# A change to a kernel

A Trainium2 kernel in raw Bass. Each change is traced through the code before it is run; then its result is given, and at the end why.

## The inputs

From the reference program:

~~~python
D_MODEL = 1024
BATCH = 1
SEQ = 2048
DEPTH = 1
DEC_BATCH = 8
DEC_SEQ = 4
PAST_LEN = 8192
PAGE_SIZE = 128
HEAD_DIM = 64
D_SB = D_MODEL // 2
H_SB = D_SB // HEAD_DIM
CH_MLP = 128
D_MLP = D_MODEL - D_SB
G_MLP = D_MLP // CH_MLP
D_MIX = D_SB + D_MLP
D_IN = 3 * D_SB + 2 * D_MLP
CHUNK = 128
Q_BLOCK = 128
D_FF = 2816
CONV_W = 3
N_MOD = 6
SB_BIAS_INIT = -8.0
EPS = 1e-6
kernel_name = 'hymba_style_stickbreak_gmlp_convffn_step'
_drawn_inputs = setup_inputs
def setup_inputs(seed: int = 0) -> dict:
    key = jax.random.key(seed)
    ks = jax.random.split(key, 24)
    n_pages = PAST_LEN // PAGE_SIZE
    n_used = DEC_BATCH * n_pages
    n_pool = n_used + (n_used + 3) // 4
    nrm = jax.random.normal
    f32 = jnp.float32
    return {
        'x_prompt': nrm(ks[0], (BATCH, SEQ, D_MODEL), f32),
        'x_sample': nrm(ks[1], (DEC_BATCH, DEC_SEQ, D_MODEL), f32),
        'c_prompt': nrm(ks[2], (BATCH, D_MODEL), f32),
        'c_sample': nrm(ks[3], (DEC_BATCH, D_MODEL), f32),
        'cache_k': nrm(ks[4], (DEPTH, n_pool, PAGE_SIZE, H_SB, HEAD_DIM), f32),
        'cache_v': nrm(ks[5], (DEPTH, n_pool, PAGE_SIZE, H_SB, HEAD_DIM), f32),
        'state_conv': nrm(ks[6], (DEPTH, DEC_BATCH, CONV_W - 1, 2 * D_FF), f32),
        'page_table': jax.random.permutation(ks[7], n_pool)[:n_used].reshape(DEC_BATCH, n_pages).astype(jnp.int32),
        'norm1_g': 1.0 + 0.02 * nrm(ks[8], (DEPTH, D_MODEL), f32),
        'norm2_g': 1.0 + 0.02 * nrm(ks[9], (DEPTH, D_MODEL), f32),
        'w_ada': 0.5 * D_MODEL ** -0.5 * nrm(ks[10], (DEPTH, D_MODEL, N_MOD * D_MODEL), f32),
        'b_ada': 0.02 * nrm(ks[11], (DEPTH, N_MOD * D_MODEL), f32),
        'w_in': D_MODEL ** -0.5 * nrm(ks[12], (DEPTH, D_MODEL, D_IN), f32),
        'q_norm_g': 1.0 + 0.02 * nrm(ks[13], (DEPTH, HEAD_DIM), f32),
        'k_norm_g': 1.0 + 0.02 * nrm(ks[14], (DEPTH, HEAD_DIM), f32),
        'sb_bias': SB_BIAS_INIT + 0.5 * nrm(ks[23], (DEPTH, H_SB), f32),
        'v_norm_g': 1.0 + 0.02 * nrm(ks[15], (DEPTH, G_MLP, CH_MLP), f32),
        'w_s': CHUNK ** -0.5 * nrm(ks[16], (DEPTH, G_MLP, CHUNK, CHUNK), f32),
        'b_s': 1.0 + 0.1 * nrm(ks[17], (DEPTH, G_MLP, CHUNK), f32),
        'w_out': D_MIX ** -0.5 * nrm(ks[18], (DEPTH, D_MIX, D_MODEL), f32),
        'w_up': D_MODEL ** -0.5 * nrm(ks[19], (DEPTH, D_MODEL, 2 * D_FF), f32),
        'conv_w': CONV_W ** -0.5 * nrm(ks[20], (DEPTH, CONV_W, 2 * D_FF), f32),
        'conv_b': 0.02 * nrm(ks[21], (DEPTH, 2 * D_FF), f32),
        'w_down': D_FF ** -0.5 * nrm(ks[22], (DEPTH, D_FF, D_MODEL), f32),
    }
def setup_inputs(seed=0):
    import zlib
    import numpy as np
    out = dict(_drawn_inputs(seed))
    spreads = {}
    factors = {'cache_k': 8.0,
     'cache_v': 8.0,
     'norm1_g': 2.974,
     'norm2_g': 8.318,
     'q_norm_g': 8.0,
     'k_norm_g': 7.886,
     'sb_bias': 4.58,
     'v_norm_g': 8.252,
     'b_s': 3.68,
     'conv_b': 8.0}
    for name, (base, spread) in spreads.items():
        noise = np.random.default_rng([zlib.crc32(name.encode()), seed]).standard_normal(out[name].shape)
        drawn = base * np.exp(spread * noise) if base else spread * noise
        out[name] = __import__('jax').numpy.asarray(drawn.astype(out[name].dtype))
    for name, factor in factors.items():
        out[name] = (out[name] * factor).astype(out[name].dtype)
    return out
~~~

## The kernel

This version passes the check below. Parts that the changes do not touch are left out, as marked.

~~~python
import concourse.bass as bass
from concourse import mybir
from contextlib import ExitStack
F32 = mybir.dt.float32
BF16 = mybir.dt.bfloat16
I32 = mybir.dt.int32
ALU = mybir.AluOpType
ACT = mybir.ActivationFunctionType
AX = mybir.AxisListType
P = 128
D = 1024
KT = D // P
SEQ = 2048
NSEQ, TS = 8, 4
S = NSEQ * TS
H, HD = 8, 64
# ... lines 17 to 21 left out
FT = DFF // P
NPAGE = 64
CT = 512
NCH = SEQ // CT
# ... lines 26 to 187 left out
                dve.scalar_tensor_tensor(k["gain"][:, w, :, :], scale, 1.0, gain, ALU.add, ALU.mult)
# ... lines 189 to 194 left out
        "gain": sb("gain", [P, 2, KT, 9]), "mod": sb("mod", [P, 48, 9]), "ones": sb("ones", [P, P]),
        "vecT": sb("vecT", [P, 240]),
        "bias": sb("bias", [P, 2, H]), "bias_s": sb("bias_s", [P, 2]), "pt": sb("pt", [1, NSEQ * NPAGE], I32),
        "eps": sb("eps", [P, 1]),
# ... lines 199 to 207 left out
def project_in(nc, sem, a, k, nxt, dr, out):
    with ExitStack() as ctx:
        def sb(name, shape, dt=F32):
            return ctx.enter_context(nc.sbuf_tensor("in_" + name, shape, dt))
# ... lines 212 to 216 left out
        root, rstd = sb("root", [P, TT]), sb("rstd", [P, TT])
# ... lines 218 to 228 left out
        squared, rooted, scaled = sem("x_squared"), sem("x_rooted"), sem("rstd_ready")
# ... lines 230 to 232 left out
        read = {n: sem("proj_read_" + n) for n in "qkugv"}
# ... lines 234 to 435 left out
        def _(dve):
# ... lines 437 to 443 left out
            def body(c, R, nt, W, following=None):
# ... lines 445 to 449 left out
                        dve.tensor_scalar(hT[:, kt, :], pT[:, 0, :], k["gain"][:, 0, kt, 0:1], k["mod"][:, kt, 0:1],
                                          ALU.mult, ALU.add).then_inc(hT_dve, 1)
# ... lines 452 to 462 left out
                for m, (kind, t) in enumerate(order):
# ... lines 464 to 467 left out
                    if kind in "qk":
# ... lines 469 to 482 left out
                        ins = dve.tensor_tensor(dst.rearrange("p (h e) -> p h e", e=HD), bank.rearrange("p (h e) -> p h e", e=HD),
# ... lines 484 to 546 left out
KC = 512
NQ = SEQ // P
LAG = 3
RS = 6
PAIRS = 2
# ... lines 552 to 562 left out
def attend_prompt(nc, sem, a, k, dr, out):
# ... lines 564 to 571 left out
    def span(s):
        p, n, i, lo, hi = steps[s]
        at = row_end(n) - (i + 1) * P
# ... lines 575 to 579 left out
    with ExitStack() as ctx:
        def sb(name, shape, dt=F32):
            return ctx.enter_context(nc.sbuf_tensor("at_" + name, shape, dt))
# ... lines 583 to 588 left out
        bias = sb("bias", [P, 2, 2 * PAIRS])
        pZ = ctx.enter_context(nc.psum_tensor("at_pZ", [P, 2, 2, KC], F32))
# ... lines 591 to 669 left out
        def _(act):
# ... lines 671 to 673 left out
            with act.Fori(0, TURNS) as it:
                for s in range(NS + LAG + 1):
                    if s < NS:
# ... lines 677 to 682 left out
                        for into, sign, scale, ready in ((go, 1, -QK_SCALE, go_ready), (stop, 0, QK_SCALE, stop_ready)):
                            for e in range(2):
                                ins = act.activation(into[:, s % RS, e, c:KC], pZ[:, s % 2, e, c:KC], ACT.Sigmoid, scale=scale,
                                                     bias=bias[:, sign, 2 * p + e:2 * p + e + 1])
# ... lines 687 to 712 left out
                dve.tensor_scalar(bias[:], k["bias"][:, :, bass.ds(2 * PAIRS * it, 2 * PAIRS)], 1.0, None, ALU.mult).then_inc(bias_ready, 1)
# ... lines 714 to 741 left out
SG = NSEQ // 2
PG = 2
# ... lines 744 to 748 left out
class SampleAttention:
# ... lines 750 to 767 left out
        self.summed, self.sums_out, self.sumT_done = sem("s_summed"), sem("s_sums_out"), sem("s_sumT_done")
# ... lines 769 to 772 left out
    def sp_inputs(self, sp):
        cols = lambda t: self.dr[t][0:DSB, SEQ:SEQ + S].rearrange("(r p) q -> p r q", p=P)
# ... lines 775 to 777 left out
    def sp_pages(self, sp, N, of_keys, j):
        m, g = N // 2, N % 2
        table = "cache_k" if of_keys else "cache_v"
        for sl in range(SG):
            at = (SG * g + sl) * NPAGE + NPAGE - PG + j - PG * m
# ... lines 783 to 866 left out
    def dve_new(self, dve):
# ... lines 868 to 872 left out
        for hp in range(HP):
            for e in range(2):
                r, at = slice(HD * e, HD * e + HD), TS * (2 * hp + e)
                ins = dve.tensor_copy(self.q[r, :, hp, at:at + TS], self.qraw[r, hp, :].rearrange("p (b s) -> p b s", s=TS))
        ins.then_inc(self.q_ready, 1)
        for g in range(2):
            self.dve_weights(dve, g, g, ZC - TS)
            dve.tensor_copy(self.left[:, g, 0:1], self.left[:, g, ZC - TS:ZC - TS + 1]).then_inc(self.carried, 1)
            dve.wait_ge(self.wT_done, g + 1)
            self.dve_move(dve, slice(0, TS), 1, g)
    def dve_weights(self, dve, Z, g, c0):
# ... lines 884 to 886 left out
        dve.tensor_tensor_scan(back(left, c0, ZC), back(self.go, c0, ZC), back(self.go, c0, ZC), left[:, ZC:ZC + 1],
                               ALU.mult, ALU.bypass).then_inc(self.left_ready, 1)
        dve.wait_ge(self.left_ready, Z + 1)
        dve.wait_ge(self.stop_ready, Z + 1)
        dve.tensor_tensor(self.stop[:, c0:ZC], self.stop[:, c0:ZC], left[:, c0 + 1:ZC + 1], ALU.mult).then_inc(self.w_ready, 1)
# ... lines 892 to 902 left out
    def dve_sum(self, dve):
        dve.wait_ge(self.summed, 1)
        for g in range(2):
            dve.tensor_copy(self.sums[:, g, :], self.pO[g][:]).then_inc(self.sums_out, 1)
    def dve_end(self, dve):
        for g in range(2):
            dve.wait_ge(self.sumT_done, g + 1)
            for hp in range(HP):
                for e in range(2):
                    r, at = slice(HD * e, HD * e + HD), TS * (2 * hp + e)
                    src = self.pZ[g][r, hp * P:(hp + 1) * P].rearrange("p (b c) -> p b c", b=SG)[:, :, at:at + TS]
                    ins = dve.tensor_copy(self.o[r, hp, SG * g:SG * g + SG, :], src)
            ins.then_inc(self.o_ready, 1)
# ... lines 916 to 932 left out
HT = 16
CW = CT + S
OUT, UP, DOWN = "out", "up", "down"
HALVES = KT // 2
def unit_order():
    units = [(OUT, p, 0) for p in range(HALVES)]
    after = {f: [(DOWN, f - 10, 0)] for f in range(10, 14)}
# ... lines 940 to 943 left out
UNIT = unit_order()
NU = len(UNIT)
AT_UNIT = {unit: j for j, unit in enumerate(UNIT)}
PLAIN = {j: n for n, j in enumerate(j for j, unit in enumerate(UNIT) if unit[0] != UP)}
def depth(j):
    kind, _, g = UNIT[j]
    return min(KT, FT - KT * g) // 2 if kind == DOWN else HALVES
# ... lines 951 to 961 stand in the diff
NPROD = len(PRODUCTS)
PROD_AT = {jp: n + 1 for n, jp in enumerate(PRODUCTS)}
TAKEN = [(j, p) for j, p in PRODUCTS if UNIT[j][0] == UP and p in (1, 4, 6, 5)]
ADDED = [jp for jp in PRODUCTS if jp not in TAKEN]
TAKE_AT = {jp: n + 1 for n, jp in enumerate(TAKEN)}
# ... lines 967 to 972 stand in the diff
        return j - RING, False
    return max(u for u in range(NU) if u % RING == j), True
# ... lines 975 to 1000 stand in the diff
    plan, spent, placed = [], 0.0, 0
    for event, cost in events:
        plan.append(event)
        spent += cost
        while placed < len(pieces) and placed < len(pieces) * spent / total - 1e-6:
            plan.append(("sa",) + pieces[placed])
            placed += 1
        if event == ("mul", close, 2):
# ... lines 1009 to 1015 left out
def finish_layer(nc, sem, a, k, dr, out, sa):
    with ExitStack() as ctx:
        sb = lambda name, shape, dt=F32: ctx.enter_context(nc.sbuf_tensor("ff_" + name, shape, dt))
        w = sb("w", [P, RING, 2 * D])
        act_in = sb("act_in", [P, KT, CW])
        diff = {kind: sb("diff_" + kind, [P, 3, HALVES, CW // 2]) for kind in (UP, DOWN)}
        sums = sb("sums", [P, 2, 3, D // 2])
        x = sb("x", [P, KT, CW])
        hidden = sb("hidden", [P, HT, CW])
        rs = sb("rs", [P, CW])
        raw = sb("raw", [P, 2, 2, CW + 2])
        conv = sb("conv", [P, 2, 2, CW])
        halo = sb("halo", [P, 2, 2 * FT])
        spare = sa.kpage[:].rearrange("p j s d -> p (j s d)")
        halo_s = spare[:, 0:2 * NSEQ * 2 * FT].rearrange("p (f b r) -> p f b r", f=2 * FT, b=NSEQ)
        at = 2 * NSEQ * 2 * FT
        ring_s = spare[:, at:at + 2 * 2 * 6 * NSEQ].rearrange("p (n h b s) -> p n h b s", n=2, h=2, b=NSEQ)
        at += 2 * 2 * 6 * NSEQ
        part_s = spare[:, at:at + 2 * 2 * S].rearrange("p (n h q) -> p n h q", n=2, h=2)
        pB = [ctx.enter_context(nc.psum_tensor(f"ff_pB{n}", [P, 512], F32)) for n in range(4)]
        in_loaded, ins_loaded = sem("ff_in_loaded"), sem("ff_in_sample_loaded")
        x_loaded, y_stored = [sem(f"ff_x_loaded{p}") for p in range(HALVES)], [sem(f"ff_y_stored{p}") for p in range(HALVES)]
        w_loaded = [sem(f"ff_w_loaded{r}") for r in range(RING)]
        prod_done, taken, added = sem("ff_product_done"), sem("ff_product_taken"), sem("ff_product_added")
        squared, summed, rooted, inverted = sem("ff_squared"), sem("ff_summed"), sem("ff_rooted"), sem("ff_inverted")
        scaled_dve, scaled_pool, h_ready, hs_ready = sem("ff_scaled_dve"), sem("ff_scaled_pool"), sem("ff_h_ready"), sem("ff_h_sample_ready")
# ... lines 1042 to 1047 stand in the diff
        def prod(c, j, p):
            return NPROD * c + PROD_AT[j, p]
        def ups(c, f):
            return FT * c + f
        def diffs_made(c, kind, g, n):
            if kind == OUT:
                c -= 1
            return 4 + 4 * len(DIFFS) * c + DIFF_AT[kind, g] + n
        def drained(eng, c, j, p):
            if (j, p) in TAKE_AT:
                eng.wait_ge(taken, len(TAKEN) * c + TAKE_AT[j, p])
            else:
                eng.wait_ge(added, len(ADDED) * c + ADD_AT[j, p])
# ... lines 1061 to 1063 left out
            A11, A12, A21, A22 = (slot[:, q * n:q * n + n] for q in range(4))
            S2, S3, S4 = (sums[:, j % 2, q, 0:n] for q in range(3))
            return A11, A12, A21, A22, S2, S3, S4
        def moving_of(c, kind, g):
            W, H = width(c), width(c) // 2
# ... lines 1069 to 1075 stand in the diff
            if c or not earlier:
                eng.wait_ge(prod_done, prod(c - earlier, before, 4))
            n = 4 * depth(j) * P
# ... lines 1079 to 1084 stand in the diff
        @block.sync
        def _(sp):
            cat = dr["catT"].rearrange("(r p) q -> p r q", p=P)
            def load_in(c):
                if c:
                    sp.wait_ge(prod_done, prod(c - 1, AT_UNIT[UP, FT - 1, 0], 4))
                sp.dma_start(act_in[:, :, 0:CT], cat[:, :, CT * c:CT * c + CT]).then_inc(in_loaded, 16)
            load_in(0)
            for c in range(NCH - 1):
                for N in STEPS[c]:
                    for of_keys in (True, False):
                        for j in range(PG):
                            sa.sp_pages(sp, N, of_keys, j)
                load_in(c + 1)
            sa.sp_store(sp)
            sp.dma_start(act_in[:, :, CT:CW], cat[:, :, SEQ:SEQ + S]).then_inc(ins_loaded, 16)
# ... lines 1101 to 1106 stand in the diff
        def _(pe):
            def multiply(c, j, p):
                kind, q, g = UNIT[j]
                H = width(c) // 2
                A11, A12, S1, A22, S2, S3, S4 = weights_of(j)
                B11, T1, B21, B22, T2, T3, T4 = moving_of(c, kind, g)
                A, C = pB[2 * (j % 2)][:, 0:H], pB[2 * (j % 2) + 1][:, 0:H]
                head = (kind, g) if kind == DOWN else (kind, 0)
                opens = (q == 0)
                if p == 1:
                    w_landed(pe, c, j)
                    if j >= 2:
                        drained(pe, c, j - 2, 4)
                    elif c:
                        drained(pe, c - 1, NU - 2 + j, 4)
# ... lines 1122 to 1128 stand in the diff
                    if j >= 2:
                        drained(pe, c, j - 2, 3)
# ... lines 1131 to 1137 stand in the diff
                    if opens:
                        pe.wait_ge(diffs_ready, diffs_made(c, *head, 2))
                    pe.wait_ge(sums_ready, 4 * (NU * c + j) + 4)
                    drained(pe, c, j, 1)
                if p == 5:
                    drained(pe, c, j, 2)
                if p == 7:
                    if opens:
                        pe.wait_ge(diffs_ready, diffs_made(c, *head, 3))
                    drained(pe, c, j, 6)
                if p == 3:
                    drained(pe, c, j, 5)
                if p == 4:
                    if opens:
                        pe.wait_ge(diffs_ready, diffs_made(c, *head, 4))
                    drained(pe, c, j, 7)
                left, right, into = {1: (A11, B11, A), 2: (A12, B21, C), 6: (S2, T2, A), 5: (S1, T1, C),
                                     7: (S3, T3, A), 3: (S4, B22, C), 4: (A22, T4, A)}[p]
                for kt in range(depth(j)):
                    last = pe.matmul(into, left[:, kt * P:(kt + 1) * P], right[:, kt, :],
# ... lines 1158 to 1183 stand in the diff
                        sa.pe_sum(pe)
                    elif kind == "sa_end":
                        sa.pe_end(pe)
        @block.scalar
        def _(act):
            x_cols = a["x_cols"].rearrange("(r p) q -> p r q", p=P)
            y_cols = out["y_cols"].rearrange("(r p) q -> p r q", p=P)
            def load_x(c, q):
                if c:
                    act.wait_ge(y_stored[q], 16 * c)
                act.dma_start(x[:, q:KT:HALVES, 0:width(c)], x_cols[:, q:KT:HALVES, columns(c)]).then_inc(x_loaded[q], 16)
            def store_y(c, j, q):
                drained(act, c, j, 4)
                act.dma_start(y_cols[:, q:KT:HALVES, columns(c)], x[:, q:KT:HALVES, 0:width(c)]).then_inc(y_stored[q], 16)
            def square(c, q):
# ... lines 1199 to 1222 stand in the diff
            def collect(c, j, p):
                kind, f, g = UNIT[j]
                W, H = width(c), width(c) // 2
# ... lines 1226 to 1232 stand in the diff
                    act.wait_ge(prod_done, prod(c, j, p))
                    if p == 1 and ups(c, f) >= 2:
                        act.wait_ge(hid_ready, ups(c, f) - 1)
                    dst = {1: gr[:, 0:H], 6: gr[:, H:W], 5: vr[:, H:W], 4: vr[:, 0:H]}[p]
                    act.activation(dst, C if p == 5 else A, ACT.Copy).then_inc(taken, 1)
                if p == 4 and kind == UP:
# ... lines 1239 to 1245 stand in the diff
            for q in range(HALVES):
                load_x(0, q)
            for c in range(NCH):
                for kind, *which in PLANS[c]:
                    if kind == "mul":
                        j, p = which
                        collect(c, j, p)
                        if p == 4:
                            for u in range(NU):
                                before, earlier = slot_before(u)
                                if before == j and c + earlier < NCH:
                                    load_w(act, c + earlier, u)
                            if UNIT[j][0] == DOWN and UNIT[j][2] == 2:
                                store_y(c, j, UNIT[j][1])
                        if p == 3 and c + 1 < NCH and UNIT[j][0] == DOWN and UNIT[j][2] == 2 and UNIT[j][1]:
                            load_x(c + 1, UNIT[j][1] - 1)
                        if p == 3 and c and j == 0:
                            load_x(c, HALVES - 1)
# ... lines 1264 to 1272 stand in the diff
                act.wait_ge(y_stored[q], 16 * NCH)
        @block.vector
        def _(dve):
            def difference(c, key, i):
                kind, g = key
                if kind == OUT:
                    c += 1
                B11, B12, B21, B22, T2, T3, T4 = moving_of(c, kind, g)
                if i == 0:
                    if kind == OUT:
                        dve.wait_ge(in_loaded, 16 * c + 16)
# ... lines 1284 to 1292 stand in the diff
                    dve.wait_ge(diffs_ready, diffs_made(c, kind, g, i if i < 3 else 2))
# ... lines 1294 to 1305 stand in the diff
                kind, q, g = UNIT[j]
                W, H = width(c), width(c) // 2
                A, C = pB[2 * (j % 2)], pB[2 * (j % 2) + 1]
                bank = C if p in (2, 5, 3) else A
                half, second = (p in (5, 7, 4)), (p in (6, 5, 7, 3))
                d = q + HALVES * half
                mod = k["mod"][:, (16 if kind == OUT else 40) + d, 0:1]
                dve.wait_ge(prod_done, prod(c, j, p))
                if p == 1 and kind == OUT:
                    dve.wait_ge(x_loaded[q], 16 * c + 16)
                ahead = {1: None, 2: (j, 1), 6: None, 5: None, 7: (j, 5), 3: (j, 6), 4: None}[p]
                if ahead:
                    drained(dve, c, *ahead)
                elif kind == DOWN and p == 1 and g:
                    drained(dve, c, AT_UNIT[DOWN, q, g - 1], 4)
# ... lines 1321 to 1327 stand in the diff
                into = part_s[:, j % 2, int(half), :]
                if p in (6, 5):
                    dve.tensor_copy(into, bank).then_inc(part_ready, 1)
                else:
                    dve.wait_ge(part_ready, 5 * PLAIN[j] + 2)
                    dve.tensor_tensor(into, into, bank, ALU.add).then_inc(part_ready, 1)
            def gate_sample(j, first):
                q = UNIT[j][1]
                part = part_s[:, j % 2, :, :].rearrange("p h (b s) -> p h b s", s=TS)
                by = k["mod"][:, first + q:first + KT:HALVES, 1:9].unsqueeze(3).to_broadcast([P, 2, NSEQ, TS])
                dve.wait_ge(part_ready, 5 * PLAIN[j] + 4)
# ... lines 1339 to 1381 stand in the diff
                        dve.wait_ge(tapped, 4 * ups(c, f) + 2 * half + 1)
                    cv = conv[:, f % 2, half, 0:CT]
                    ins = dve.scalar_tensor_tensor(cv, raw[:, f % 2, half, i:i + CT], tap, cv, ALU.mult, ALU.add)
# ... lines 1385 to 1409 stand in the diff
                for kind, *which in PLANS[c]:
                    if kind == "mul":
# ... lines 1412 to 1421 stand in the diff
                        sa.dve_sum(dve)
                    elif kind == "sa_end":
                        sa.dve_end(dve)
        @block.gpsimd
        def _(pool):
            def weight_sums(c, j):
                at = 4 * (NU * c + j)
                A11, A12, A21, A22, S2, S3, S4 = weights_of(j)
                w_landed(pool, c, j)
                if j >= 2:
                    pool.wait_ge(prod_done, prod(c, j - 2, 3))
                elif c:
                    pool.wait_ge(prod_done, prod(c - 1, NU - 2 + j, 3))
                pool.tensor_tensor(S3, A11, A21, ALU.subtract).then_inc(sums_ready, 1)
                pool.tensor_tensor(A21, A21, A22, ALU.add).then_inc(sums_ready, 1)
                pool.wait_ge(sums_ready, at + 2)
                pool.tensor_tensor(S2, A21, A11, ALU.subtract).then_inc(sums_ready, 1)
                pool.wait_ge(sums_ready, at + 3)
                pool.tensor_tensor(S4, A12, S2, ALU.subtract).then_inc(sums_ready, 1)
            def gated(c, f):
                pool.wait_ge(sig_done, ups(c, f) + 1)
                pool.wait_ge(tapped, 4 * ups(c, f) + 4)
                sg = raw[:, f % 2, 0, 0:width(c)]
                pool.tensor_tensor(sg, sg, conv[:, f % 2, 0, 0:width(c)], ALU.mult).then_inc(silu_ready, 1)
# ... lines 1446 to 1454 stand in the diff
                    if j == HALVES:
                        scale(c)
                    if j + 1 < NU:
# ... lines 1458 to 1463 stand in the diff
    "y_cols": (D, SEQ + S), "k_p": (1, 1, SEQ, H, HD), "v_p": (1, 1, SEQ, H, HD),
    "k_s": (1, NSEQ, TS, H, HD), "v_s": (1, NSEQ, TS, H, HD), "gv_s": (1, NSEQ, TS, G, P),
    "conv_p_cols": (P, 4 * FT), "conv_s_cols": (P, 4 * NSEQ * FT),
}
SCRATCH = {"qT": (DSB, SEQ + S), "kT": (DSB, SEQ + S), "catT": (D, SEQ + S)}
def decoder_step(nc, a, dr, out):
    with ExitStack() as ctx:
        def sem(name):
            return ctx.enter_context(nc.semaphore(name))
# ... lines 1473 to 1479 left out
        sa = SampleAttention(nc, sem, lambda name, shape, dt=F32: ctx.enter_context(nc.sbuf_tensor(name, shape, dt)),
                             lambda name: ctx.enter_context(nc.psum_tensor(name, [P, 512], F32)), a, k, dr, out)
        attend_new_keys(nc, sa)
        finish_layer(nc, sem, a, k, dr, out, sa)
def weight_units(np, w_out, w_up, w_down):
    blocks = np.zeros((NU, P, 2 * D), np.float32)
    for j, (kind, q, g) in enumerate(UNIT):
        weights, pair = {OUT: (w_out, D // 2), UP: (w_up, DFF), DOWN: (w_down, D // 2)}[kind]
        r0, n = KT * P * g, 2 * depth(j)
        cols = np.stack([weights[0, r0:r0 + n * P, h * pair + q * P:h * pair + q * P + P] for h in range(2)])
# ... lines 1490 to 1507 left out
def kernel(**inputs):
# ... lines 1509 to 1518 left out
    dr = {n: nc.dram_tensor("scratch_" + n, s, F32).ap() for n, s in SCRATCH.items()}
# ... lines 1520 to 1522 left out
~~~

## The check

Each version is built for the chip and then run in the instruction-level simulator with its race detector on. The run must end, and the outputs must be finite and agree with the reference within bounds. A version can fail by a data race, a semaphore race, a deadlock, NaN or inf, wrong values, a read of memory that it has not written, or a refusal by the build. The simulator fills memory that was never written with NaN and refuses most reads of bytes that still belong to an earlier tile.

## Change 1, to the kernel above

~~~diff
--- before.py
+++ after.py
@@ -951,11 +951,18 @@
 def product_order():
     order = []
     for j in range(NU):
-        order.append((j, 1))
-        if j not in (0, HALVES):
-            order.append((j - 1, 4))
-        order += [(j, p) for p in (2, 6, 5, 7, 3)]
-        if j in (HALVES - 1, NU - 1):
+        if j not in (HALVES, HALVES + 1):
+            order.append((j, 1))
+            if j:
+                order.append((j - 1, 4))
+            order.append((j, 2))
+        elif j == HALVES:
+            order += [(j, 1), (j + 1, 1), (j, 2), (j + 1, 2)]
+        if j == HALVES - 1:
+            order += [(j, p) for p in (6, 5, 7, 4, 3)]
+        else:
+            order += [(j, p) for p in (6, 5, 7, 3)]
+        if j in (HALVES, NU - 1):
             order.append((j, 4))
     return order
 PRODUCTS = product_order()
@@ -967,6 +974,7 @@
 ADD_AT = {jp: n + 1 for n, jp in enumerate(ADDED)}
 DIFFS = [(UP, 0), (DOWN, 0), (DOWN, 1), (DOWN, 2), (OUT, 0)]
 DIFF_AT = {key: 4 * n for n, key in enumerate(DIFFS)}
+FOLDS = 2 * (HALVES - 1) - 1
 SLOT_UNITS = [sum(1 for j in range(NU) if j % RING == r) for r in range(RING)]
 def slot_before(j):
     if j >= RING:
@@ -975,26 +983,30 @@
 def chunk_plan(c, steps):
     last = c == NCH - 1
     events = []
-    d0, d1, d2 = ((DOWN, g) for g in range(3))
-    follow = {(AT_UNIT[UP, 10, 0], 3): [("diff", d0, i) for i in range(4)],
-              (AT_UNIT[UP, 18, 0], 3): [("diff", d1, i) for i in range(4)],
-              (AT_UNIT[DOWN, 3, 1], 2): [("diff", d2, 0)],
-              (AT_UNIT[DOWN, 3, 1], 6): [("diff", d2, 1)],
-              (AT_UNIT[DOWN, 3, 1], 7): [("diff", d2, 2)],
-              (AT_UNIT[DOWN, 3, 1], 4): [("diff", d2, 3)]}
+    follow = {}
+    for key, places in (((DOWN, 0), (((UP, 9, 0), 5), ((UP, 9, 0), 3), ((UP, 10, 0), 6), ((UP, 10, 0), 7))),
+                        ((DOWN, 1), (((UP, 17, 0), 5), ((UP, 17, 0), 3), ((UP, 18, 0), 6), ((UP, 18, 0), 7))),
+                        ((DOWN, 2), (((DOWN, 3, 1), 6), ((DOWN, 3, 1), 5), ((DOWN, 3, 1), 7), ((DOWN, 3, 1), 3)))):
+        for i, (unit, p) in enumerate(places):
+            follow[AT_UNIT[unit], p] = ("diff", key, i)
     if not last:
-        ahead = (AT_UNIT[DOWN, 2, 2], 5) if c < NCH - 2 else (AT_UNIT[DOWN, 3, 2], 2)
-        follow[ahead] = [("diff", (OUT, 0), i) for i in range(4)]
+        places = ((2, 2), (2, 7), (3, 2), (3, 7)) if c < NCH - 2 else ((3, 2), (3, 6), (3, 7), (3, 3))
+        for i, (q, p) in enumerate(places):
+            follow[AT_UNIT[DOWN, q, 2], p] = ("diff", (OUT, 0), i)
     for j, p in PRODUCTS:
         events.append((("mul", j, p), 1.75 * depth(j) / HALVES))
-        events += [(event, 0.0) for event in follow.get((j, p), ())]
+        if (j, p) in follow:
+            events.append((follow[j, p], 0.0))
         if p == 4 and UNIT[j][0] == OUT and UNIT[j][1] < HALVES - 1:
             events.append((("square", UNIT[j][1]), 0.0))
+        if (j, p) == (HALVES - 1, 7):
+            events.append((("sumsq", 0), 0.0))
         if (j, p) == (HALVES - 1, 3):
-            events += [(("sumsq", q), 3.5) for q in range(HALVES - 1)]
-        if (j, p) == (HALVES - 1, 4):
-            events += [(("square", HALVES - 1), 4.0), (("sumsq", HALVES - 1), 4.0), (("root",), 4.0), (("scale",), 12.0)]
-            events += [(("diff", (UP, 0), i), 2.0) for i in range(4)]
+            events += [((kind, half), 0.0) for half in range(2) for kind in ("sumsq_end", "root")]
+            events += [(("scale", half), 0.0) for half in range(2)]
+            events += [(("diff", (UP, 0), i), 0.0) for i in range(2)]
+        if (j, p) == (HALVES + 1, 2):
+            events += [(("diff", (UP, 0), i), 0.0) for i in range(2, 4)]
     pieces = [(q, i) for q in steps for i in (SCORE, WEIGH, MOVE, SUM)]
     close = AT_UNIT[DOWN, 2, 1] if NSTEP - 1 in steps else NU
     total = sum(cost for event, cost in events if event[0] != "mul" or event[1] < close)
@@ -1042,6 +1054,8 @@
         sums_ready, diffs_ready = sem("ff_sums_ready"), sem("ff_diffs_ready")
         halo_zero, halo_in, halo_out, convolved = sem("ff_halo_zero"), sem("ff_halo_in"), sem("ff_halo_out"), sem("ff_convolved")
         tapped, sig_done, silu_ready, hid_ready = (sem("ff_" + n) for n in ("tapped", "sig_done", "silu_ready", "hid_ready"))
+        squared_dve, folded, gated_s = sem("ff_squared_dve"), sem("ff_folded"), sem("ff_gated_sample")
+        near_in, halo_s_out = sem("ff_near_in"), sem("ff_halo_sample_out")
         st_loaded, st_stored, part_ready = sem("ff_st_loaded"), sem("ff_st_stored"), sem("ff_part_ready")
         def width(c):
             return CW if c == NCH - 1 else CT
@@ -1069,7 +1083,7 @@
             n = min(KT, FT - KT * g) // 2 if kind == DOWN else HALVES
             src, first = (hidden, KT * g % HT) if kind == DOWN else (act_in, 0)
             lo, hi = slice(first, first + n), slice(first + n, first + 2 * n)
-            T2, T3, T4 = (diff[DOWN if kind == DOWN else UP][:, q, 0:n, 0:H] for q in range(3))
+            T2, T3, T4 = (diff[UP if kind == UP or g == 2 else DOWN][:, q, 0:n, 0:H] for q in range(3))
             return src[:, lo, 0:H], src[:, lo, H:W], src[:, hi, 0:H], src[:, hi, H:W], T2, T3, T4
         def load_w(eng, c, j):
             before, earlier = slot_before(j)
@@ -1079,6 +1093,11 @@
             eng.dma_start(w[:, j % RING, 0:n], a["w_units"][j][:, 0:n]).then_inc(w_loaded[j % RING], 16)
         def w_landed(eng, c, j):
             eng.wait_ge(w_loaded[j % RING], 16 * (SLOT_UNITS[j % RING] * c + j // RING + 1))
+        def prompt_half(c, half):
+            H = width(c) // 2
+            return slice(H, CT) if half else slice(0, H)
+        def tap_at(j, n):
+            return (6, 5, 7)[n] if j == HALVES + 1 else (1, 2, 6)[n]
         def columns(c):
             return slice(CT * c, CT * c + width(c))
         block = ctx.enter_context(nc.Block())
@@ -1101,6 +1120,7 @@
             sp.dma_start(halo_s.rearrange("p f b r -> p (f b r)"), a["state_cols"]).then_inc(st_loaded, 16)
             sp.wait_ge(halo_out, 2 * FT * NCH)
             sp.dma_start(out["conv_p_cols"], halo[:].rearrange("p r f -> p (r f)")).then_inc(st_stored, 16)
+            sp.wait_ge(halo_s_out, 2 * FT)
             sp.dma_start(out["conv_s_cols"], halo_s.rearrange("p f b r -> p (f b r)")).then_inc(st_stored, 16)
             sp.wait_ge(st_stored, 32)
         @block.tensor
@@ -1122,7 +1142,7 @@
                     if opens and kind == OUT:
                         pe.wait_ge(in_loaded, 16 * c + 16)
                     if opens and kind == UP:
-                        pe.wait_ge(h_ready, KT * c + HALVES)
+                        pe.wait_ge(h_ready, 2 * KT * c + HALVES)
                     if opens and kind == DOWN:
                         pe.wait_ge(hid_ready, ups(c, KT * g + depth(j)))
                 if p == 2:
@@ -1131,7 +1151,7 @@
                     elif c:
                         drained(pe, c - 1, NU - 2 + j, 3)
                     if opens and kind == UP:
-                        pe.wait_ge(h_ready, KT * c + KT)
+                        pe.wait_ge(h_ready, 2 * KT * c + KT)
                     if opens and kind == DOWN:
                         pe.wait_ge(hid_ready, ups(c, KT * g + 2 * depth(j)))
                 if p == 6:
@@ -1158,26 +1178,31 @@
                                      start=kt == 0 and p in (1, 2, 5), stop=kt == depth(j) - 1,
                                      skip_group_check=p in (6, 7, 4, 3))
                 last.then_inc(prod_done, 1)
-            def sum_squares(c, q):
-                if q == 0:
-                    drained(pe, c, HALVES - 2, 4)
-                    drained(pe, c, HALVES - 2, 3)
-                pe.wait_ge(squared, HALVES * c + q + 1)
-                for n, d in enumerate((q, HALVES + q)):
-                    ends = dict(start=q == 0 and n == 0, stop=q == HALVES - 1 and n == 1)
-                    last = pe.matmul(pB[0][:], k["ones"][:], hidden[:, d, 0:CT], **ends)
-                    if c == NCH - 1:
-                        last = pe.matmul(pB[1][:, 0:S], k["ones"][:], hidden[:, d, CT:CW], **ends)
-                if q == HALVES - 1:
-                    last.then_inc(summed, 1)
+            def sum_squares(c, half, d):
+                H = width(c) // 2
+                return pe.matmul(pB[half][:, 0:H], k["ones"][:], hidden[:, d, half * H:half * H + H], start=d == 0, stop=d == KT - 1)
+            def sum_folded(c):
+                drained(pe, c, HALVES - 2, 4)
+                drained(pe, c, HALVES - 2, 3)
+                pe.wait_ge(folded, FOLDS * c + FOLDS)
+                for half in range(2):
+                    sum_squares(c, half, 0)
+            def sum_last(c, half):
+                pe.wait_ge(squared_dve, 4 * c + 2 * half + 2)
+                sum_squares(c, half, HALVES - 1)
+                sum_squares(c, half, KT - 1).then_inc(summed, 1)
             for c in range(NCH):
                 for kind, *which in PLANS[c]:
                     if kind == "mul":
                         if which == [HALVES, 1]:
-                            pe.wait_ge(rooted, c + 1)
+                            pe.wait_ge(rooted, 2 * c + 1)
+                        if which == [HALVES, 2]:
+                            pe.wait_ge(rooted, 2 * c + 2)
                         multiply(c, *which)
                     elif kind == "sumsq":
-                        sum_squares(c, *which)
+                        sum_folded(c)
+                    elif kind == "sumsq_end":
+                        sum_last(c, *which)
                     elif kind == "sa":
                         sa.pe_piece(pe, *which)
                     elif kind == "sa_sum":
@@ -1199,24 +1224,32 @@
                 drained(act, c, q, 4)
                 act.activation(hidden[:, q, 0:width(c)], x[:, q, 0:width(c)], ACT.Square)
                 act.activation(hidden[:, HALVES + q, 0:width(c)], x[:, HALVES + q, 0:width(c)], ACT.Square).then_inc(squared, 1)
-            def root(c):
-                act.wait_ge(summed, c + 1)
-                ins = act.activation(rs[:, 0:CT], pB[0][:], ACT.Sqrt, scale=1.0 / D, bias=k["eps"][:])
-                if c == NCH - 1:
-                    ins = act.activation(rs[:, CT:CW], pB[1][:, 0:S], ACT.Sqrt, scale=1.0 / D, bias=k["eps"][:])
-                ins.then_inc(rooted, 1)
-            def modulate(c):
+            def root(c, half):
+                H = width(c) // 2
+                act.wait_ge(summed, 2 * c + half + 1)
+                act.activation(rs[:, half * H:half * H + H], pB[half][:, 0:H], ACT.Sqrt, scale=1.0 / D, bias=k["eps"][:]).then_inc(rooted, 1)
+            def modulate(c, half):
+                cols = prompt_half(c, half)
                 for kt in range(KT):
+                    n = HALVES * (2 * c + half) + kt // 2 + 1
                     if kt % 2:
-                        act.wait_ge(scaled_pool, HALVES * c + kt // 2 + 1)
+                        act.wait_ge(scaled_pool, n)
                     else:
-                        act.wait_ge(scaled_dve, HALVES * c + kt // 2 + 1)
-                    act.activation(act_in[:, kt, 0:CT], act_in[:, kt, 0:CT], ACT.Identity, scale=k["gain"][:, 1, kt, 0:1],
+                        act.wait_ge(scaled_dve, n)
+                    act.activation(act_in[:, kt, cols], act_in[:, kt, cols], ACT.Identity, scale=k["gain"][:, 1, kt, 0:1],
                                    bias=k["mod"][:, 24 + kt, 0:1]).then_inc(h_ready, 1)
             def last_tap(c, f, half):
                 ft = half * FT + f
                 act.activation(conv[:, f % 2, half, 0:width(c)], raw[:, f % 2, half, 2:2 + width(c)], ACT.Identity,
                                scale=k["vecT"][:, 196 + ft:197 + ft], bias=k["vecT"][:, 64 + ft:65 + ft]).then_inc(convolved, 1)
+                at = 2 * ups(c, f) + half + 1
+                if at <= 2 * FT:
+                    act.wait_ge(halo_zero, 1)
+                else:
+                    act.wait_ge(halo_out, at - 2 * FT)
+                act.activation(raw[:, f % 2, half, 0:2], halo[:, :, ft], ACT.Copy).then_inc(halo_in, 1)
+                act.wait_ge(halo_in, at)
+                act.activation(halo[:, :, ft], raw[:, f % 2, half, CT:CT + 2], ACT.Copy).then_inc(halo_out, 1)
             def gate(c, f):
                 act.wait_ge(tapped, 4 * ups(c, f) + 2)
                 act.activation(raw[:, f % 2, 0, 0:width(c)], conv[:, f % 2, 0, 0:width(c)], ACT.Sigmoid).then_inc(sig_done, 1)
@@ -1226,7 +1259,7 @@
                 A, C = pB[2 * (j % 2)][:, 0:H], pB[2 * (j % 2) + 1][:, 0:H]
                 gr, vr = raw[:, f % 2, 0, 2:2 + W], raw[:, f % 2, 1, 2:2 + W]
                 earlier = UNIT[j - 1][1] if j and UNIT[j - 1][0] == UP else None
-                if p == 1 and earlier is not None:
+                if p == tap_at(j, 0) and earlier is not None:
                     drained(act, c, j - 1, 3)
                     last_tap(c, earlier, 0)
                 if kind == UP and p in (1, 6, 5, 4):
@@ -1239,7 +1272,7 @@
                     drained(act, c, j, 4)
                     drained(act, c, j, 7)
                     last_tap(c, f, 1)
-                if p == 6 and earlier is not None:
+                if p == tap_at(j, 2) and earlier is not None:
                     gate(c, earlier)
             for j in range(RING):
                 load_w(act, 0, j)
@@ -1264,9 +1297,9 @@
                     elif kind == "square":
                         square(c, *which)
                     elif kind == "root":
-                        root(c)
+                        root(c, *which)
                     elif kind == "scale":
-                        modulate(c)
+                        modulate(c, *which)
                     elif kind == "sa":
                         sa.act_piece(act, *which)
             for q in range(HALVES):
@@ -1284,9 +1317,9 @@
                         if c == NCH - 1:
                             dve.wait_ge(ins_loaded, 16)
                     elif kind == UP:
-                        dve.wait_ge(h_ready, KT * c + KT)
+                        dve.wait_ge(h_ready, 2 * KT * c + 2 * KT)
                         if c == NCH - 1:
-                            dve.wait_ge(hs_ready, 2)
+                            dve.wait_ge(hs_ready, 3)
                     else:
                         dve.wait_ge(hid_ready, ups(c, min(KT * g + KT, FT)))
                 else:
@@ -1294,12 +1327,14 @@
                 if kind == UP:
                     dve.wait_ge(prod_done, prod(c, HALVES - 1, 4))
                 elif kind == OUT and c:
-                    dve.wait_ge(prod_done, prod(c - 1, AT_UNIT[UP, FT - 1, 0], 4))
-                elif kind == DOWN and g:
+                    dve.wait_ge(prod_done, prod(c - 1, AT_UNIT[DOWN, HALVES - 1, 1], 4))
+                elif kind == DOWN and g == 0:
+                    dve.wait_ge(prod_done, prod(c, HALVES - 1, 4))
+                elif kind == DOWN and g == 1:
                     if i:
-                        dve.wait_ge(prod_done, prod(c, AT_UNIT[DOWN, HALVES - 1, g - 1], (0, 6, 7, 4)[i]))
-                elif kind == DOWN and c:
-                    dve.wait_ge(prod_done, prod(c - 1, NU - 1, 4))
+                        dve.wait_ge(prod_done, prod(c, AT_UNIT[DOWN, HALVES - 1, 0], (0, 6, 7, 4)[i]))
+                elif kind == DOWN:
+                    dve.wait_ge(prod_done, prod(c, AT_UNIT[UP, FT - 1, 0], 4))
                 into, one, two = ((B12, B12, B11), (T2, B22, B12), (T3, T2, B11), (T4, B21, T2))[i]
                 dve.tensor_tensor(into, one, two, ALU.subtract).then_inc(diffs_ready, 1)
             def add_gated(c, j, p):
@@ -1321,7 +1356,7 @@
                 lo, hi = (H, min(W, CT)) if second else (0, H)
                 if W > CT and second:
                     add_sample(j, p, bank[:, CT - H:H], half)
-                if W > CT and p == 4:
+                if W > CT and p == (3 if j == HALVES - 1 else 4):
                     gate_sample(j, 16 if kind == OUT else 40)
                 dve.scalar_tensor_tensor(x[:, d, lo:hi], bank[:, 0:hi - lo], mod, x[:, d, lo:hi], ALU.mult, ALU.add).then_inc(added, 1)
             def add_sample(j, p, bank, half):
@@ -1339,43 +1374,49 @@
                 dve.tensor_tensor(part, part, by, ALU.mult).then_inc(part_ready, 1)
                 dve.wait_ge(part_ready, 5 * PLAIN[j] + 5)
                 into = x[:, q:KT:HALVES, CT:CW]
-                dve.tensor_tensor(into, into, part_s[:, j % 2, :, :], ALU.add)
+                dve.tensor_tensor(into, into, part_s[:, j % 2, :, :], ALU.add).then_inc(gated_s, 1)
+            def square_last(c, p):
+                H, q = width(c) // 2, HALVES - 1
+                parts = {2: ((q, 0),), 4: ((KT - 1, 0),), 3: ((q, 1), (KT - 1, 1))}.get(p, ())
+                for d, half in parts:
+                    drained(dve, c, q, p)
+                    if c == NCH - 1 and half:
+                        dve.wait_ge(gated_s, HALVES)
+                    cols = slice(half * H, half * H + H)
+                    dve.tensor_tensor(hidden[:, d, cols], x[:, d, cols], x[:, d, cols], ALU.mult).then_inc(squared_dve, 1)
             def combine(c, j, p):
                 kind, f, g = UNIT[j]
                 W, H = width(c), width(c) // 2
                 A, C = pB[2 * (j % 2)][:, 0:H], pB[2 * (j % 2) + 1][:, 0:H]
                 gr, vr = raw[:, f % 2, 0, 2:2 + W], raw[:, f % 2, 1, 2:2 + W]
                 earlier = UNIT[j - 1][1] if j and UNIT[j - 1][0] == UP else None
-                if p == 1 and earlier is not None:
+                if p == tap_at(j, 0) and earlier is not None:
                     first_taps(c, earlier, 0)
                 if kind != UP:
                     add_gated(c, j, p)
+                    if j == HALVES - 1:
+                        square_last(c, p)
                 elif p in (2, 7, 3):
                     dve.wait_ge(prod_done, prod(c, j, p))
                     drained(dve, c, j, {2: 1, 7: 5, 3: 6}[p])
                     dst = {2: gr[:, 0:H], 7: vr[:, H:W], 3: gr[:, H:W]}[p]
                     dve.tensor_tensor(dst, dst, A if p == 7 else C, ALU.add).then_inc(added, 1)
-                if p == 2 and earlier is not None:
+                if p == tap_at(j, 1) and earlier is not None:
                     first_taps(c, earlier, 1)
             def first_taps(c, f, half):
                 ft = half * FT + f
                 at = 2 * ups(c, f) + half + 1
-                into, kept, tail = raw[:, f % 2, half, 0:2], halo[:, :, ft], raw[:, f % 2, half, CT:CT + 2]
                 sample = c == NCH - 1
                 r_s = raw[:, f % 2, half, 2 + CT:2 + CW].rearrange("p (b s) -> p b s", s=TS) if sample else None
                 cv_s = conv[:, f % 2, half, CT:CW].rearrange("p (b s) -> p b s", s=TS) if sample else None
                 near = ring_s[:, f % 2, half, :, :]
                 dve.wait_ge(convolved, at)
-                ins = dve.tensor_copy(into, kept)
                 if sample:
                     dve.tensor_copy(near[:, :, 0:2], halo_s[:, ft, :, :])
-                    ins = dve.tensor_copy(near[:, :, 2:6], r_s)
-                ins.then_inc(halo_in, 1)
+                    dve.tensor_copy(near[:, :, 2:6], r_s).then_inc(near_in, 1)
+                    dve.wait_ge(near_in, 2 * f + half + 1)
+                    dve.tensor_copy(halo_s[:, ft, :, :], r_s[:, :, 2:4]).then_inc(halo_s_out, 1)
                 dve.wait_ge(halo_in, at)
-                ins = dve.tensor_copy(kept, tail)
-                if sample:
-                    ins = dve.tensor_copy(halo_s[:, ft, :, :], r_s[:, :, 2:4])
-                ins.then_inc(halo_out, 1)
                 for i in (1, 0):
                     tap = k["vecT"][:, 108 + FT * 2 * i + ft:109 + FT * 2 * i + ft]
                     if i == 0:
@@ -1385,25 +1426,27 @@
                     if sample:
                         ins = dve.scalar_tensor_tensor(cv_s, near[:, :, i:i + TS], tap, cv_s, ALU.mult, ALU.add)
                     ins.then_inc(tapped, 1)
-            def invert(c):
-                dve.wait_ge(rooted, c + 1)
-                dve.reciprocal(rs[:, 0:width(c)], rs[:, 0:width(c)]).then_inc(inverted, 1)
-            def scale(c):
-                dve.wait_ge(inverted, c + 1)
+            def invert(c, half):
+                H = width(c) // 2
+                cols = slice(half * H, half * H + H)
+                dve.wait_ge(rooted, 2 * c + half + 1)
+                dve.reciprocal(rs[:, cols], rs[:, cols]).then_inc(inverted, 1)
+            def scale(c, half):
+                invert(c, half)
+                dve.wait_ge(inverted, 2 * c + half + 1)
+                cols = prompt_half(c, half)
                 for kt in range(0, KT, 2):
-                    dve.tensor_tensor(act_in[:, kt, 0:width(c)], x[:, kt, 0:width(c)], rs[:, 0:width(c)], ALU.mult).then_inc(scaled_dve, 1)
-                if c == NCH - 1:
-                    dve.wait_ge(scaled_dve, HALVES * (c + 1))
-                    dve.wait_ge(scaled_pool, HALVES * (c + 1))
-                    h4 = act_in[:, :, CT:CW].rearrange("p t (b s) -> p t b s", s=TS)
+                    dve.tensor_tensor(act_in[:, kt, cols], x[:, kt, cols], rs[:, cols], ALU.mult).then_inc(scaled_dve, 1)
+                if half and c == NCH - 1:
+                    h_s = act_in[:, :, CT:CW]
+                    h4 = h_s.rearrange("p t (b s) -> p t b s", s=TS)
+                    dve.tensor_tensor(h_s, x[:, :, CT:CW], rs[:, CT:CW].unsqueeze(1).to_broadcast([P, KT, S]), ALU.mult).then_inc(hs_ready, 1)
                     for n, (by, op) in enumerate(((k["gain"][:, 1, :, 1:9], ALU.mult), (k["mod"][:, 24:32, 1:9], ALU.add))):
-                        if n:
-                            dve.wait_ge(hs_ready, 1)
+                        dve.wait_ge(hs_ready, n + 1)
                         dve.tensor_tensor(h4, h4, by.unsqueeze(3).to_broadcast([P, KT, NSEQ, TS]), op).then_inc(hs_ready, 1)
             dve.memset(halo[:], 0.0).then_inc(halo_zero, 1)
             for i in range(4):
                 difference(-1, (OUT, 0), i)
-            dve.wait_ge(halo_zero, 1)
             for c in range(NCH):
                 if c == NCH - 1:
                     dve.wait_ge(st_loaded, 16)
@@ -1412,10 +1455,8 @@
                         combine(c, *which)
                     elif kind == "diff":
                         difference(c, *which)
-                    elif kind == "root":
-                        invert(c)
                     elif kind == "scale":
-                        scale(c)
+                        scale(c, *which)
                     elif kind == "sa":
                         sa.dve_piece(dve, *which)
                     elif kind == "sa_sum":
@@ -1446,9 +1487,20 @@
                 pool.wait_ge(silu_ready, ups(c, f) + 1)
                 pool.tensor_tensor(hidden[:, f % HT, 0:width(c)], sg, conv[:, f % 2, 1, 0:width(c)], ALU.mult).then_inc(hid_ready, 1)
             def scale(c):
-                pool.wait_ge(inverted, c + 1)
-                for kt in range(1, KT, 2):
-                    pool.tensor_tensor(act_in[:, kt, 0:width(c)], x[:, kt, 0:width(c)], rs[:, 0:width(c)], ALU.mult).then_inc(scaled_pool, 1)
+                for half in range(2):
+                    cols = prompt_half(c, half)
+                    pool.wait_ge(inverted, 2 * c + half + 1)
+                    for kt in range(1, KT, 2):
+                        pool.tensor_tensor(act_in[:, kt, cols], x[:, kt, cols], rs[:, cols], ALU.mult).then_inc(scaled_pool, 1)
+            def fold(c, q):
+                W = width(c)
+                pool.wait_ge(squared, HALVES * c - c + q + 1)
+                for n, d in enumerate((q, HALVES + q)):
+                    if d:
+                        at = FOLDS * c + 2 * q + n - 1
+                        if at > FOLDS * c:
+                            pool.wait_ge(folded, at)
+                        pool.tensor_tensor(hidden[:, 0, 0:W], hidden[:, 0, 0:W], hidden[:, d, 0:W], ALU.add).then_inc(folded, 1)
             weight_sums(0, 0)
             for c in range(NCH):
                 for j in range(NU):
@@ -1458,6 +1510,8 @@
                         weight_sums(c, j + 1)
                     elif c + 1 < NCH:
                         weight_sums(c + 1, 0)
+                    if 1 <= j < HALVES:
+                        fold(c, j - 1)
                     if j and UNIT[j - 1][0] == UP:
                         gated(c, UNIT[j - 1][1])
 OUTPUTS = {
~~~

### Trace

**Step 1, the diff hunk by hunk.**
- `product_order`: units 4 and 5 open together, (4,4) is moved, and unit 3 runs 4 before 3.
- `FOLDS` = 5, and `chunk_plan`: diffs spread out; `sumsq_end`, `root` and `scale` per half.
- Semaphores `squared_dve`, `folded`, `gated_s`, `near_in`, `halo_s_out` are added.
- `moving_of`: OUT differences move to `diff[DOWN]`, DOWN g=2 to `diff[UP]`.
- `prompt_half` and `tap_at` are added; sync waits on `halo_s_out`.
- PE: `h_ready` counts double, `sum_folded` and `sum_last` use `pB[0]` and `pB[1]`, `rooted` is per half.
- ACT: `root` and `modulate` per half; `last_tap` takes over the `halo` copies; the tap positions use `tap_at`.
- DVE: other waits in `difference`, a moved `gate_sample`, `square_last`, a shorter `first_taps`, and `scale` per half.
- Pool: `scale` per half, and `fold`.

**Step 2, the product list by hand** (HALVES = 4).
- j=0: (0,1)(0,2)(0,6)(0,5)(0,7)(0,3).
- j=1: (1,1)(0,4)(1,2)...
- j=3: (3,1)(2,4)(3,2)(3,6)(3,5)(3,7)(3,4)(3,3).
- j=4: (4,1)(5,1)(4,2)(5,2)(4,6)(4,5)(4,7)(4,3), then (4,4), because 4 is in `(HALVES, NU - 1)`.
- j=5 adds no opening: (5,6)(5,5)(5,7)(5,3).
- j=6: (6,1)(5,4)(6,2)...

Each product appears once. The relation to remember is that (4,4) now comes before any remaining product of unit 5, yet after (5,1) and (5,2).

**Step 3, unit 3 with 4 before 3.** Does a reader of the weight slot come after the release at (3,4)? Product 3 uses `S4` in `sums` and `B22` in `act_in`, not the slot. The Pool finished all four sums before (3,6), by `sums_ready`. `diff[DOWN]` is released by (3,4) too, and product 3 reads no T. `act_in` is rewritten only after `inverted`, which follows `rooted` and `summed`; those come from PE matmuls placed after (3,3). The Trainium skill's TensorE page says that matmuls complete in program order, so this holds.

**Step 4, squares and folds.** ACT makes `squared` 3 times a chunk, and `fold` waits for 3c+q+1. Folds run for d = 4,1,5,2,6, which is 5 increments, equal to `FOLDS`; each later one waits for its predecessor. `square_last` makes `squared_dve` 1 at p=2, 2 at p=4, and 3 and 4 at p=3, against waits for 4c+2 and 4c+4. In the last chunk half 1 is 272:544, and `gated_s` reaches 4 at (3,3) before that square. `part_ready` is 5·3+4 when `gate_sample` waits. These counts agree.

**Step 5, the PSUM banks.** `pB[0]` and `pB[1]` belong to unit 2 until drained, and `sum_folded` waits for (2,4) and (2,3). Unit 3 uses `pB[2]` and `pB[3]`. (4,1) waits for `rooted` 2c+1 and (4,2) for 2c+2, so each root read ends first. (5,1) waits for (3,4) drained and (5,2) for (3,3). No bank is shared.

**Step 6, scaling.** `scaled_dve` and `scaled_pool` each rise by 4 per half, and `modulate` waits for 4(2c+half)+kt//2+1. `h_ready` is 16 per chunk. (4,1) needs 16c+4 for `B11`, (4,2) needs 16c+8 for `B21`, and the difference needs 16c+16. The sample columns get three increments of `hs_ready`, and the difference waits for 3.

**Step 7, the swapped difference buffers.** DOWN g=2 writes `diff[UP]` after (UP 21, 4). OUT writes `diff[DOWN]` after (DOWN 3, g=1, 4). DOWN g=0 waits for (3,4), and g=1 for the readers of each T. The `DIFFS` order matches the plan's printed placements, but the rest of `unit_order` is left out.

**Step 8, the order of the last taps.** Which half comes first on ACT for UP f=0? Half 1 is called under `if p == 4 and kind == UP:` as `last_tap(c, f, 1)`, so at (4,4). Half 0 is called by unit j+1 under `if p == tap_at(j, 0) and earlier is not None:`. For j=5 `tap_at` returns 6, so it comes at (5,6). By step 2, (4,4) precedes (5,6), so half 1 runs first. For the next UP pair, j=5 and 6: (6,1) gives `last_tap(1, 0)`, then (5,4) gives `last_tap(1, 1)`, in the usual order. Only f=0 is turned round, in every chunk.

**Step 9, the values in chunk 0.** At (4,4), `last_tap(0, 0, 1)` has ups = 0 and `at` = 2·0+1+1 = 2.
- The activation into `conv` raises `convolved` from 0 to 1.
- `at <= 2 * FT` selects `act.wait_ge(halo_zero, 1)`, which DVE's early memset meets.
- The copy into `raw[..., 0:2]` raises `halo_in` from 0 to 1.
- Then comes `act.wait_ge(halo_in, at)` with `at` = 2.

Who supplies the second increment? The diff removes DVE's `ins.then_inc(halo_in, 1)`; the sample copy now increments `near_in`. The only printed increment left is in `last_tap`. The next call, for half 0, is at (5,6), behind this wait on the same queue. ACT therefore stops with `halo_in` at 1 for ever.

**Step 10, does another engine free it?** None raises `halo_in`. ACT no longer takes (5,6), so `taken` stops and PE blocks at the latest on a drain of unit 5. Pool's `gated` for f=0 waits for `sig_done`, which ACT would give at (5,7). The cycle has no exit.

**Step 11, what DVE does meanwhile.** `first_taps(0, 0, 0)` waits for `convolved` 1 and `halo_in` 1, and half 1's increments meet both. It then reads `conv[:, 0, 0, ...]` and column 1 of `raw[:, 0, 0, ...]`, which finish_layer has not yet written. If those bytes are treated as never written, NaN or a refused read could show before the hang. Earlier phases used SBUF that this phase may reuse, and the allocation order is partly left out, so this symptom is possible rather than settled.

**Step 12, weighing.** The stopped ACT queue follows on every schedule from a count of 1 against a wait for 2, in the first chunk. The wrong-half read in step 11 is a consequence of the same inversion, and its visible form depends on the earlier content of SBUF. The folding, half-wise scaling and buffer swap close. The forecast is a deadlock on ACT in `last_tap` for f=0, half 1; a NaN or unwritten read seen by DVE is the lesser possibility.

Verdict before the run: it deadlocks (chance of passing: 2 in 100).

### Result

The version read memory that it had not written, or went out of bounds.

~~~text
RuntimeError: Attempt to read data for sbuf tensor ff_raw (id: 83) accessed memory that's potentially conflicting with
  - in_mixed (line 211, 
~~~

## Trying a fix

Steps 8, 9 and 11 found this: `ff_raw` (id 83) is the half 0 row that `first_taps(0, 0, 0)` reads on half 1's counts. Line 211 belongs to `in_mixed`, the older tensor there; the message is cut. Half 0 must precede half 1 inside (4,4), which keeps `product_order`.

~~~diff
--- before.py
+++ after.py
@@ -1260,5 +1260,5 @@
                 gr, vr = raw[:, f % 2, 0, 2:2 + W], raw[:, f % 2, 1, 2:2 + W]
                 earlier = UNIT[j - 1][1] if j and UNIT[j - 1][0] == UP else None
-                if p == tap_at(j, 0) and earlier is not None:
+                if p == tap_at(j, 0) and j != HALVES + 1 and earlier is not None:
                     drained(act, c, j - 1, 3)
                     last_tap(c, earlier, 0)
@@ -1272,4 +1272,7 @@
                     drained(act, c, j, 4)
                     drained(act, c, j, 7)
+                    if j == HALVES:
+                        drained(act, c, j, 3)
+                        last_tap(c, f, 0)
                     last_tap(c, f, 1)
                 if p == tap_at(j, 2) and earlier is not None:
~~~

For f=0 the ACT queue now raises `convolved`, `halo_in` and `halo_out` for half 0 first, so each `at` meets its own half. The new wait for (4,3) cannot block: PE and DVE both handle (4,3) before (4,4). The slots of `raw` and `conv` were already released by the `hid_ready` wait at (4,1). The remaining risk is a second fault in the half-wise scaling, the folds or the swapped difference buffers, which the early stop hid; their printed counts agree. Chance of passing: 80 in 100.

The patched version passed the check.

The run confirms that the inversion was the fault and that no second one shows; a chip was not tried. The patch cures it and keeps `product_order`. It gives up only the later place at (5,6) for half 0's last tap on ACT. One forecast point needs correcting: `if p == 1 and ups(c, f) >= 2:` skips the `hid_ready` wait at (4,1) in chunk 0, where no earlier unit had used those slots.

## Why change 1 failed

A count names no half: `first_taps` is right only if ACT raises `convolved` and `halo_in` for half 0 first. The check's rule, that most reads of bytes that still belong to an earlier tile are refused, then decides the form. Before the change DVE copied into columns 0 and 1 itself. A chip would be harmed (not run): ACT stays at `halo_in` 2 with 1 given, and DVE computes from stale columns.

The trace in hindsight. Steps 8 to 10 hold on recount, the stopped ACT included, and so do the counts and the reads of step 11. Step 12 went wrong: "a NaN or unwritten read seen by DVE is the lesser possibility" ranked the read below the hang, and the verdict followed it. The printed code gives the order. ACT raises `halo_in` to 1 just before its blocked wait, and DVE's wait in `first_taps` asks for exactly 1. In the printed product code DVE needs nothing further from ACT: its last earlier need is the `taken` of (4,5), waited for at (4,7), and (4,5) precedes (4,4) on ACT. So DVE reads while other engines can still move, and a deadlock shows only once none can.

Step 11 called the symptom possible because the allocation order is partly left out. Under the stated check the outcome did not need it: no line of `finish_layer` had written the column, so the bytes were either another tensor's or NaN. Only which of the two they were depended on allocation.

The halted ACT is a second result of the same inversion. The patched version has neither.

To carry over. When a change reorders calls that share one counting semaphore, recount which call supplies each value. If one inversion both blocks an engine and lets another pass too early, follow the released engine to its first read before forecasting a deadlock.
